# A change to a kernel

A Trainium2 kernel in raw Bass. Each change is traced through the code before it is run; then its result is given, and at the end why.

## The inputs

From the reference program:

~~~python
D_MODEL = 1024
BATCH = 1
SEQ = 256
DEPTH = 1
DEC_BATCH = 8
DEC_SEQ = 16
PAST_LEN = 256
CHUNK = 64
Q_BLOCK = 128
N_MEM = 256
H_MLA = 8
Q_LORA = 256
KV_LORA = 128
NOPE_DIM = 64
ROPE_DIM = 32
V_DIM = 64
ROPE_THETA = 10000.0
MLA_SCALE = (NOPE_DIM + ROPE_DIM) ** -0.5
H_FOX = 8
HD_FOX = 64
FOX_SCALE = HD_FOX ** -0.5
FORGET_BIAS_INIT = 3.0
H_MEM = 4
HD_MEM = 128
MEM_SCALE = HD_MEM ** -0.5
N_BRANCH = 3
N_EXPERTS = 64
TOP_K = 8
N_GROUPS = 8
TOPK_GROUPS = 4
D_EXPERT = 256
D_SHARED = 256
ROUTED_SCALE = 2.5
ALPHA = (2 * DEPTH) ** 0.25
BETA = (8 * DEPTH) ** -0.25
NORM_EPS = 1e-5
NEG_INF = -1e30
IN_WIDTHS = (Q_LORA, KV_LORA, ROPE_DIM, H_FOX * HD_FOX, H_FOX * HD_FOX, H_FOX * HD_FOX, H_FOX,
             H_MEM * HD_MEM, N_BRANCH * D_MODEL)
D_IN = sum(IN_WIDTHS)
kernel_name = "hybrid_mla_fox_memory_moe_stream_step"
~~~

The reference program's inputs, by name, type and shape:

~~~text
x_prompt: float32 [1, 256, 1024]
x_sample: float32 [8, 16, 1024]
mem_prompt: float32 [1, 256, 1024]
cache_mla_latent: float32 [1, 8, 256, 128]
cache_mla_krope: float32 [1, 8, 256, 32]
cache_fox_k: float32 [1, 8, 256, 8, 64]
cache_fox_v: float32 [1, 8, 256, 8, 64]
cache_fox_logf: float32 [1, 8, 256, 8]
cache_mem_k: float32 [1, 8, 256, 4, 128]
cache_mem_v: float32 [1, 8, 256, 4, 128]
ln1_g: float32 [1, 1024]
ln1_b: float32 [1, 1024]
w_in: float32 [1, 1024, 5544]
b_f: float32 [1, 8]
q_norm_g: float32 [1, 256]
w_q_up: float32 [1, 256, 768]
kv_norm_g: float32 [1, 128]
w_kv_up: float32 [1, 128, 1024]
w_mem_k: float32 [1, 1024, 512]
w_mem_v: float32 [1, 1024, 512]
w_br_mla: float32 [1, 512, 1024]
w_br_fox: float32 [1, 512, 1024]
w_br_mem: float32 [1, 512, 1024]
w_out: float32 [1, 1024, 1024]
ln2_g: float32 [1, 1024]
ln2_b: float32 [1, 1024]
w_router: float32 [1, 1024, 64]
router_bias: float32 [1, 64]
w_e_gate: float32 [1, 64, 1024, 256]
w_e_up: float32 [1, 64, 1024, 256]
w_e_down: float32 [1, 64, 256, 1024]
w_s_gate: float32 [1, 1024, 256]
w_s_up: float32 [1, 1024, 256]
w_s_down: float32 [1, 256, 1024]
~~~

## The kernel

This version passes the check below. Parts that the changes do not touch are left out, as marked.

~~~python
from contextlib import ExitStack
import numpy as np
import concourse.bass as bass
from concourse import mybir
F32 = mybir.dt.float32
I32 = mybir.dt.int32
ALU = mybir.AluOpType
ACT = mybir.ActivationFunctionType
AX = mybir.AxisListType.X
P = 128
D = 1024
KD = D // P
SEQ, NB, NQ, PAST, NMEM = 256, 8, 16, 256, 256
TT = 3
T = TT * P
H, HM = 8, 4
QL, KVL, RD, ND = 256, 128, 32, 64
CHUNK = 64
E, TOPK, NG, TG = 64, 8, 8, 4
FE = 256
CAP = 64
PAIRS = E // 2
CHUNK_CAP = 32
MORE = 92
FIXED = PAIRS + 1
LAST = PAIRS + MORE // 4
EARLY = PAIRS // 2 - 2
COLS = E + MORE + 16
# ... lines 29 to 49 left out
def constants():
# ... lines 51 to 76 left out
    half = RD // 2
    inv = np.float32(10000.0) ** (-np.arange(half, dtype=np.float32) / np.float32(half))
    pos = np.concatenate([np.arange(SEQ), PAST + np.arange(P) % NQ]).astype(np.float32)
# ... lines 80 to 127 left out
def plan():
# ... lines 129 to 137 left out
        for half in range(2):
# ... lines 139 to 204 left out
        for half in range(2):
            s.append(("T", "y", j, half))
    for j in range(TT):
# ... lines 208 to 231 stand in the diff
    U = units()
    PLAN = plan()
    WU = w_units()
    NW = 4
    pos_in = {}
    count = {"P": 0, "S": 0, "T": 0, "V": 0}
    for st in PLAN:
        if st[0] in count:
            pos_in[st] = count[st[0]]
            count[st[0]] += 1
    def done_at(*st):
        return pos_in[st] + 1
# ... lines 244 to 258 left out
    first_of = {"lat": 0, "fk": 2, "fv": 4, "fq": 6, "mq": 8, "mk": 10, "mv": 12, "g": 14, "br": 26, "out": 32, "s_gate": 36, "s_up": 37, "s_down": 38}
    with ExitStack() as ctx:
        def region(name, cols):
            return ctx.enter_context(nc.sbuf_tensor(name, [P, cols], F32))
        def sem(name):
            return ctx.enter_context(nc.semaphore(name))
# ... lines 265 to 267 left out
            def take(self, *shape):
                n = int(np.prod(shape))
                v = self.reg[:, self.at:self.at + n]
                self.at += n
                assert self.at <= self.cols, (self.at, self.cols)
                if len(shape) == 2:
                    v = v.rearrange("p (a b) -> p a b", b=shape[1])
                if len(shape) == 3:
                    v = v.rearrange("p (a b c) -> p a b c", b=shape[1], c=shape[2])
                return v
# ... lines 278 to 281 left out
        xT = region("xT", 3072)[:, :].rearrange("p (k t) -> p k t", k=KD)
        R_O = region("branch_out", o_cols)
        R_Y = region("merge", y_cols)
        R_W = region("weight_ring", w_cols)
        R_A = region("arena", a_cols)
        R_M = region("small", m_cols)
        idx = ctx.enter_context(nc.sbuf_tensor("idx", [P, 8], I32))
        table = ctx.enter_context(nc.sbuf_tensor("table", [1, 96], I32))
        def cc(name, rows=P):
            o, w = CST[name]
            return cst[0:rows, o:o + w]
# ... lines 293 to 345 left out
        M = Space(R_M, m_cols)
# ... lines 347 to 354 left out
        rt = M.take(3, 128)
# ... lines 356 to 373 left out
        N = Space(R_Y, y_cols)
        w_rt = N.take(KD, E)
        rb_b = N.take(E)
        sc, sel, masked, rep, mask, tmp3 = (N.take(TT, E) for _ in range(6))
        g8 = N.take(24, 8)
        gs, gm = N.take(24), N.take(24)
        TGP = R_W[:, 6144:6144 + TT * COLS * 3].rearrange("p (j x) -> p j x", j=TT)
        tgp = TGP.rearrange("p j (e c) -> p j e c", c=3)
        t8 = N.take(TT, TOPK)
        wsum = N.take(TT)
        counts, chunks, first, more_n = (N.take(1) for _ in range(4))
        over = N.take(10)
        offs = N.take(MORE)
        since, is_in, begun, shift = (N.take(MORE) for _ in range(4))
        pcol = [N.take(TT, 12) for _ in range(2)]
        info = N.take(LAST + 4, 2)
        now_info = N.take(2, 2)
        fresh = N.take(2)
        empty = N.take(1)
        XO = Space(R_O, o_cols)
        onehot = [XO.take(TT, 2, CAP) for _ in range(2)]
        after_onehot = XO.at
        xgT = [XO.take(KD, P) for _ in range(2)]
# ... lines 397 to 399 left out
        back = [XO.take(T) for _ in range(2)]
        xg = [R_M[:, mark_fr:mark_fr + D], R_W[:, 2 * D:3 * D]]
        yo = [R_W[:, i * D:(i + 1) * D] for i in range(2)]
# ... lines 403 to 408 stand in the diff
        ew_down = [v[:, 4096:6144].rearrange("p (m n) -> p m n", m=2) for v in ew]
        sh_gate, sh_upw = (R_W[:, i * 2048:(i + 1) * 2048].rearrange("p (k f) -> p k f", k=KD) for i in range(2))
# ... lines 411 to 413 left out
        ps = {r: [ctx.enter_context(nc.psum_tensor(f"ps_{r}{i}", [P, 512], F32)) for i in range(2)] for r in "PSTV"}
        done = {r: sem(f"{r}_done") for r in "PSTV"}
        free = {r: sem(f"{r}_free") for r in "PSTV"}
# ... lines 417 to 448 left out
        router_loaded = sem("router_loaded")
# ... lines 450 to 455 left out
        mask_ready = sem("mask_ready")
        count_ready = sem("count_ready")
        flag_ready = sem("flag_ready")
# ... lines 459 to 463 left out
        slots_done = sem("slots_done")
        idx_ready = sem("idx_ready")
        info_ready = sem("info_ready")
        back_ready = sem("back_ready")
# ... lines 468 to 470 left out
        xg_cleared = sem("xg_cleared")
# ... lines 472 to 480 left out
        yo_ready = sem("yo_ready")
        summed = sem("summed")
        added = sem("added")
        gathers_started = sem("gathers_started")
        now_copied = sem("now_copied")
# ... lines 486 to 491 stand in the diff
        last_added = sem("last_added")
        more_step = sem("more_step")
# ... lines 494 to 502 left out
        def if_more(eng):
            eng.wait_ge(flag_ready, 1)
# ... lines 505 to 508 left out
        tiles = [ps["V"][0], ps["V"][1], ps["S"][1]]
        block = ctx.enter_context(nc.Block())
        def w_load(eng, n):
            name, k0, c0, w = WU[n] if len(WU[n]) == 4 else WU[n] + (0, 0, 0)
            if n >= NW:
                ring = last_use[n - NW][0]
                eng.wait_ge(done[ring], done_at(*last_use[n - NW]))
# ... lines 516 to 526 left out
        def _(sp):
# ... lines 528 to 622 left out
            sp.wait_ge(done["P"], done_at("P", "sh", 3))
# ... lines 624 to 627 left out
            sp.wait_ge(flag_ready, 1)
# ... lines 629 to 647 left out
        def _(pool):
# ... lines 649 to 653 left out
            pool.wait_ge(free["P"], done_at("P", "fk", 2))
            store_pair(pool, "fox_k", fk_tok)
            pool.wait_ge(free["P"], done_at("P", "fv", 2))
            store_pair(pool, "fox_v", fv_tok)
            pool.wait_ge(free["P"], done_at("P", "mk", 1))
            pool.dma_start(flat_out("p_mem_k", 2), mk_tok).then_inc(stored, 16)
# ... lines 660 to 671 stand in the diff
                if not isinstance(n, int) or n >= 2:
                    pool.wait_ge(xg_turned, 2 * n - 2)
# ... lines 674 to 681 stand in the diff
            for n in range(2 * EARLY + 3, FIXED):
                gather(n, n % 2)
            pool.wait_ge(xg_loaded[0], 16 * (FIXED // 2 + 1))
# ... lines 685 to 694 left out
        def _(pe):
            mm = nc.tensor.matmul
            def bank(st):
                n = pos_in[st]
                if n >= 2:
                    pe.wait_ge(free[st[0]], n - 1)
                return ps[st[0]][n % 2]
            def w_wait(n):
                s = n % NW
                per = [32 if WU[m][0] == "lat" else 16 for m in range(n + 1) if m % NW == s]
                pe.wait_ge(w_loaded[s], sum(per))
                return wring[:, s]
            def tr(out, in_, n):
                return nc.tensor.transpose(out, in_, ident[0:n, 0:n])
            def tok_major(st, first, src, j, w):
                out = bank(st)
                for k in range(KD):
                    if k % 4 == 0:
                        slot = w_wait(first + k // 4)
                    last = mm(out[:, 0:w], src[:, k, j * P:(j + 1) * P], slot[:, k % 4, 0:w], start=(k == 0), stop=(k == KD - 1))
                last.then_inc(done["P"], 1)
            def feat_major(st, first, m):
                out = bank(st)
                for k in range(KD):
                    if k % 4 == 0:
                        slot = w_wait(first + k // 4)
# ... lines 721 to 791 left out
            def gate_products(n, k0):
                st = ("P", "g", n)
                out = bank(st) if k0 == 0 else ps["P"][pos_in[st] % 2]
                slot = w_wait(first_of["g"] + (n // TT) * 2 + k0 // 4)
# ... lines 796 to 798 left out
                if k0 == KD - 2:
                    last.then_inc(done["P"], 1)
            def slot_tokens(n, par, quad=False):
                w = 12 if quad else 6
                pe.wait_ge(onehot_built, n + 1)
                for j in range(TT):
# ... lines 805 to 821 stand in the diff
                if ring == "T":
                    if key[0] == "x":
                        _, j, half = key
                        pe.wait_ge(x_loaded[j], 16)
                        out = bank(st)
# ... lines 827 to 909 left out
                elif ring == "P":
                    if key[0] == "lat":
                        pe.wait_ge(free["T"], done_at("T", "x", key[1], 1))
# ... lines 913 to 915 left out
                    elif key[0] in ("mk", "mv"):
                        pe.wait_ge(free["T"], done_at("T", "mem", 1, 1))
# ... lines 918 to 920 left out
                    elif key[0] == "qr":
                        j = key[1]
                        pe.wait_ge(free["T"], done_at("T", "lat", j))
                        pe.wait_ge(up_loaded, 32)
                        out = bank(st)
                        for k in range(2):
                            wv = w_q[:, k, :].rearrange("p (h c) -> p h c", h=H)[:, :, ND:ND + RD]
# ... lines 928 to 935 left out
                    elif key[0] == "qa":
                        h = key[1]
                        pe.wait_ge(free["P"], done_at("P", "qn", h))
                        pe.wait_ge(free["T"], done_at("T", "uk", 1))
                        out = bank(st)
                        mm(out[:, 0:T], wukT[0:64, h, :], qn_up[0:64, h % 2, :], start=True, stop=True).then_inc(done["P"], 1)
# ... lines 942 to 955 stand in the diff
                    n = key[0]
# ... lines 957 to 967 stand in the diff
                        if key[1] == "p":
                            pe.wait_ge(cst_loaded, 16)
                            pe.wait_ge(logf_ready, 1)
                            mm(out[0:40, 0:256], LFn[:, 0, :], cst[:, CST["tri"][0]:CST["tri"][0] + 256], start=True, stop=False)
                            last = mm(out[0:40, P:256], LFn[:, 1, :], cc("tri"), start=False, stop=True)
# ... lines 973 to 981 left out
                    elif key[0] == "ov":
                        kind, g, i, q, rows, keys = U[key[1]]
                        pe.wait_ge(free["V"], done_at("V", "o", key[1]))
# ... lines 985 to 994 left out
                    elif key[0] == "b":
                        _, br, cb, j = key
                        pe.wait_ge(free["T"], done_at("T", "o", len(U) - 1))
                        slot = w_wait(first_of["br"] + br * 2 + cb)
# ... lines 999 to 1002 left out
                    elif key[0] == "out":
                        _, j, half = key
                        pe.wait_ge(free["T"], done_at("T", "y", j, 1))
                        out = bank(st)
                        for k in range(KD):
                            if k % 4 == 0:
# ... lines 1009 to 1029 stand in the diff
                        w_wait(first_of["s_down"])
                        out = bank(st)
                        for m in range(2):
# ... lines 1033 to 1035 left out
            def turn(n, q, count):
                pe.wait_ge(xg_loaded[q], 16 * count)
# ... lines 1038 to 1042 left out
                        last = nc.tensor.transpose(ps["T"][half][:, k * P:(k + 1) * P], xv[:, half * 4 + k, :], ident)
                    last.then_inc(xg_turned, 1)
            def step(n, q, loaded, quad=False, turned=None, listed=False, lists=None):
                pe.wait_ge(xgT_ready, 2 * n + 2)
                for sems, w, bank, finished in ((gate_loaded, ew_gate, ps["P"][0], gate_done), (up_loaded2, ew_up, ps["P"][1], up_done)):
# ... lines 1048 to 1056 left out
                pe.wait_ge(idx_ready, n + 3 if lists is None else lists)
                for m in range(2):
                    last = nc.tensor.transpose(ps["S"][0][:, m * P:(m + 1) * P], hid.rearrange("c (f m) -> c m f", m=2)[:, m, :], ident)
                last.then_inc(hid_turned, 1)
                pe.wait_ge(yo_ready, 2 * n + 2)
                pe.wait_ge(back_ready, n + 1)
# ... lines 1063 to 1072 left out
                for half in range(2):
                    pe.wait_ge(added, 6 * n + 10 + half)
                    for m in range(2):
                        for r, wide, h in strips(q, quad):
# ... lines 1077 to 1086 stand in the diff
            for n in range(2 * EARLY, PAIRS):
                step(n, n % 2, [(n % 2, 32 * (n // 2 + 1))], turned=(n + 1) // 2 + 1, listed=n + 3 < FIXED, lists=min(n + 3, FIXED))
            step(PAIRS, 0, [(0, 32 * (PAIRS // 2 + 1)), (1, 32 * (PAIRS // 2 + 1))], quad=True, lists=FIXED)
            with if_more(pe):
                for n in range(FIXED, FIXED + 2):
                    slot_tokens(n, n % 2, True)
# ... lines 1093 to 1105 left out
        def _(act):
            chain = [0]
            def link(ins):
                chain[0] += 1
                ins.then_inc(act_step, 1)
                act.wait_ge(act_step, chain[0])
# ... lines 1112 to 1122 left out
            for st in PLAN:
                ring, key = st[0], st[1:]
                if ring == "P":
# ... lines 1126 to 1166 left out
                    last.then_inc(free["P"], 1)
# ... lines 1168 to 1172 left out
                elif ring == "V" and key[0] == "b":
                    n = (key[1] * 2 + key[2]) * TT + key[3]
                    if n == 0:
                        store_gates()
                        act.wait_ge(gates_stored, 16 * 6 * TT)
                        act.wait_ge(free["V"], done_at("V", "o", len(U) - 1))
                        for m in range(2):
                            act.dma_start(egate[m], gates_dram[m]).then_inc(gates_loaded[m], 16)
                    if n + 2 < 6 * TT:
                        act.wait_ge(free["V"], done_at(*st))
# ... lines 1183 to 1191 left out
                elif ring == "S":
# ... lines 1193 to 1197 left out
                    fn(prob[n % 3][0:rows, 0:nk * P], ps["S"][n % 2][0:rows, 0:nk * P], ACT.Exp, bias=mx[0:rows, n:n + 1],
                       accum_out=sm[0:rows, n:n + 1]).then_inc(exp_ready, 1)
                    store_gates()
                elif ring == "ln1stats":
                    j = key[0]
# ... lines 1203 to 1209 stand in the diff
                act.wait_ge(gate_done, n + 1)
                fn(sil, ps["P"][0][:, 0:256], ACT.Silu).then_inc(silu_ready, 1)
                act.wait_ge(back_ready, n + 2)
                for half in range(2):
                    act.wait_ge(down_done, 2 * n + half + 1)
                    fn(yo[q][:, half * 512:(half + 1) * 512], ps["V"][half][:, :], ACT.Copy, scale=now_info[:, q, 1:2])\
                        .then_inc(yo_ready, 1)
# ... lines 1217 to 1221 left out
            act.wait_ge(yo_ready, 2 * FIXED + 2)
            with if_more(act):
# ... lines 1224 to 1226 left out
                act.wait_ge(yo_ready, 2 * LAST + 2)
# ... lines 1228 to 1233 left out
        def _(dve):
# ... lines 1235 to 1237 left out
            def link(ins):
                steps[now[0]] += 1
                ins.then_inc(now[0], 1)
                dve.wait_ge(now[0], steps[now[0]])
# ... lines 1242 to 1250 left out
            def prep(n):
# ... lines 1252 to 1255 left out
                if n >= 3:
                    dve.wait_ge(done["S"], n - 2)
                if kind == "fox" and (g == "s" or q == 0):
                    dve.wait_ge(free["V"], done_at("V", "c", g))
                if kind == "fox" and g == "p" and q == 0:
                    link(V.tensor_scalar(LH[i % 2], FX, cc("oh")[:, i:i + 1], None, ALU.mult))
                if g == "s" and kind == "fox":
                    ts = slice(256 + NQ * i, 256 + NQ * (i + 1))
# ... lines 1264 to 1269 left out
                if g == "s" and kind == "mem":
                    ts = slice(256 + NQ * i, 256 + NQ * (i + 1))
                    link(V.tensor_copy(qbd_mem[:, :, 0:NQ], mqT[:, :, ts]))
                dve.sem_inc(prep_ready, 1)
            def norm_stats(j):
# ... lines 1275 to 1277 left out
                V.bn_aggr(rt[:, 0, 2 * j:2 * j + 2], st6).then_inc(lnv_ready, 1)
            def norm_apply(j, base, ready):
                dve.wait_ge(rstd1_ready, base + j + 1)
                xv = x_sb[:, j, :]
# ... lines 1282 to 1288 stand in the diff
                link(V.tensor_tensor(sel, sc, rb_b.unsqueeze(1).to_broadcast([P, TT, E]), ALU.add))
                for j in range(TT):
                    for g in range(NG):
                        ins = V.max(g8[:, j * NG + g, :], sel[:, j, g * 8:(g + 1) * 8])
                link(ins)
                link(V.tensor_tensor(gs, g8[:, :, 0], g8[:, :, 1], ALU.add))
# ... lines 1295 to 1298 left out
                for j in range(TT):
                    V.tensor_tensor(more[j], gk[j], gi[j], ALU.is_gt)
                    ins = V.tensor_tensor(same[j], gk[j], gi[j], ALU.is_equal)
                link(ins)
                link(V.tensor_tensor(rep, rep, cc("before").unsqueeze(1).to_broadcast([P, TT, E]), ALU.mult))
                link(V.tensor_tensor(masked, masked, rep, ALU.add))
                for j in range(TT):
                    ins = V.tensor_reduce(gm[:, j * 8:(j + 1) * 8], more[j], AX, ALU.add)
# ... lines 1307 to 1310 left out
                for j in range(TT):
                    ins = V.tensor_tensor(grouped[j], sel[:, j, :].rearrange("p (g c) -> p g c", g=8), keep[j], ALU.mult)
                link(ins)
                link(V.tensor_scalar(gm, gm, 1.0, 1e30, ALU.subtract, ALU.mult))
                for j in range(TT):
                    ins = V.tensor_tensor(grouped[j], grouped[j], keep[j], ALU.add)
                link(ins)
                for j in range(TT):
                    ins = V.max(t8[:, j, :], masked[:, j, :])
                link(ins)
                for j in range(TT):
                    ins = V.match_replace(rep[:, j, :], t8[:, j, :], masked[:, j, :], -3e38)
                link(ins)
                V.tensor_tensor(mask, rep, masked, ALU.not_equal).then_inc(mask_ready, 1)
                dve.wait_ge(mask_ready, 1)
                link(V.tensor_tensor(rep, sc, mask, ALU.mult))
                link(V.tensor_reduce(wsum, rep, AX, ALU.add))
                link(V.reciprocal(wsum, wsum))
                for j in range(TT):
                    V.tensor_scalar(tgp[:, j, 0:E, 1], rep[:, j, :], wsum[:, j:j + 1], 2.5, ALU.mult, ALU.mult)
                    ins = V.tensor_scalar(tgp[:, j, 0:E, 0], mask[:, j, :], 0.0, cc("tok")[:, j:j + 1], ALU.mult, ALU.add)
# ... lines 1332 to 1356 stand in the diff
                    e = dve.value_load(table[0:1, i:i + 1], min_val=0, max_val=E - 1)
                    ins = V.tensor_copy(tgp[:, :, E + i:E + i + 1, :].rearrange("p j o c -> p j (o c)"),
                                        tgp[:, :, bass.ds(e, 1), :].rearrange("p j o c -> p j (o c)"))
                link(ins)
                at = tgp[:, :, E + lo:E + hi, 2]
                link(V.tensor_tensor(at, at, offs[:, lo:hi].unsqueeze(1).to_broadcast([P, TT, hi - lo]), ALU.subtract))
            def build_onehot(n, par, quad=False):
                strips_n, wide = (4, CHUNK_CAP) if quad else (2, CAP)
                first_col = E + (n - PAIRS) * 4 if quad else 2 * n
                V.tensor_copy(pcol[par][:, :, 0:3 * strips_n], tgp[:, :, bass.ds(first_col, strips_n), :].rearrange("p j h c -> p j (h c)"))\
                    .then_inc(column_copied, 1)
                dve.wait_ge(column_copied, n + 1)
                iota = cc("iota")[:, 0:wide].unsqueeze(1).to_broadcast([P, strips_n, wide])
                for j in range(TT):
                    pos = pcol[par][:, j, 0:3 * strips_n].rearrange("p (h c) -> p h c", c=3)[:, :, 2:3].to_broadcast([P, strips_n, wide])
# ... lines 1372 to 1379 stand in the diff
                    V.tensor_copy(fresh[r:r + wide, 1:2], out[r:r + wide, 3 * h + 1:3 * h + 2])
                dve.wait_ge(empty_found, n + 1)
# ... lines 1382 to 1388 stand in the diff
                    dve.wait_ge(done["T"], done_at(*st))
                    src = ps["T"][pos_in[st] % 2]
                    src4 = src[:, :].rearrange("p (k t) -> p k t", k=4)
                    if key[0] in ("x", "mem", "y", "x1"):
                        dst = {"x": xT, "mem": memT, "y": yT, "x1": xT}[key[0]]
# ... lines 1394 to 1397 left out
                    elif key[0] == "lat":
                        ts = slice(key[1] * P, (key[1] + 1) * P)
# ... lines 1400 to 1414 left out
                    elif key[0] == "clat":
                        b = key[1]
                        n = next(i for i, u in enumerate(U) if u[:3] == ("mla", "s", b))
                        dve.wait_ge(done["S"], n - 2)
                        V.tensor_copy(latTc.rearrange("p (t c) -> p t c", t=2), src4[:, 0:2, :])
                        last = V.tensor_copy(krTc[0:RD].rearrange("p (t c) -> p t c", t=2), src4[0:RD, 2:4, :])
                    elif key[0] in ("cfk", "cmk"):
# ... lines 1422 to 1424 left out
                        dve.wait_ge(done["S"], n - 2)
                        dst = fkTc if key[0] == "cfk" else mkTc
                        last = V.tensor_copy(dst[:, :, t * P:(t + 1) * P], src4)
                    elif key[0] == "o":
                        kind, g, i, q, rows, keys = U[key[1]]
                        sv = src[:, 0:P].rearrange("p (m c) -> p m c", m=4)
                        ts = slice(256 + NQ * i, 256 + NQ * (i + 1))
# ... lines 1432 to 1452 left out
                elif ring == "rms":
                    dve.wait_ge(free["P"], done_at("P", "lat", 2))
                    dve.wait_ge(vec_loaded, 48)
                    for j in range(TT):
                        link(V.tensor_tensor_reduce(scr, lat_raw[:, j, 0:QL], lat_raw[:, j, 0:QL], 1.0, 0.0,
                                                    ALU.mult, ALU.add, ssq[:, j:j + 1]))
                        ins = V.tensor_tensor_reduce(scr[:, 0:KVL], lat_raw[:, j, QL:QL + KVL], lat_raw[:, j, QL:QL + KVL],
# ... lines 1460 to 1471 left out
                    for j in range(TT):
                        V.scalar_tensor_tensor(qn[:, j, :], lat_raw[:, j, 0:QL], rst[:, j:j + 1], gq_b, ALU.mult, ALU.mult)
                        ins = V.scalar_tensor_tensor(latn[:, j, :], lat_raw[:, j, QL:QL + KVL], rst[:, 3 + j:4 + j], gkv_b,
# ... lines 1475 to 1494 left out
                elif ring == "fades":
# ... lines 1496 to 1498 left out
                    for sign, r in ((-1.0, 0), (1.0, 64)):
                        for tt in range(2):
                            V.tensor_scalar(LFc[:, tt, r:r + 64].rearrange("p (b h) -> p b h", h=H), old[:, tt], sign, None, ALU.mult)
                        ins = V.tensor_scalar(LFs[:, r:r + 64].rearrange("p (b h) -> p b h", h=H), new, sign, None, ALU.mult)
# ... lines 1503 to 1507 left out
                    V.tensor_reduce(mx[0:rows, n:n + 1], ps["S"][n % 2][0:rows, 0:nk * P], AX, ALU.max, negate=True)\
# ... lines 1509 to 1513 left out
                    dve.sem_inc(free["S"], 1)
# ... lines 1515 to 1520 left out
                elif ring == "V":
# ... lines 1522 to 1555 left out
                    elif key[0] == "ov":
# ... lines 1557 to 1560 left out
                        else:
                            ts = slice(256 + NQ * i, 256 + NQ * (i + 1))
                            last = V.tensor_copy(oT[:, 0, :, ts], src[:, 0:64].rearrange("p (m c) -> p m c", m=4))
                    elif key[0] == "b":
# ... lines 1565 to 1569 left out
                        if br:
                            dve.wait_ge(free["V"], done_at("V", "b", br - 1, cb, j))
                        if br == 0:
                            last = V.tensor_tensor(yv, src[:, :], e, ALU.mult)
                        else:
                            link(V.tensor_tensor(e, src[:, :], e, ALU.mult))
                            last = V.tensor_tensor(yv, yv, e, ALU.add)
                    elif key[0] == "out":
# ... lines 1578 to 1587 stand in the diff
                        last = V.tensor_copy(wsum[0:1, 1:2], wsum[0:1, 0:1])
                    elif key[0] == "shd":
                        _, j, half = key
                        dve.wait_ge(x1_stored, 16)
# ... lines 1592 to 1598 stand in the diff
                    dve.wait_ge(free["V"], done_at("V", "out", key[0], 1))
                    norm_stats(key[0])
# ... lines 1601 to 1612 stand in the diff
                    tables()
                elif ring == "shact":
                    dve.wait_ge(free["P"], done_at("P", "sh", 3))
                    V.tensor_tensor(sh_sil, sh_sil, sh_up, ALU.mult).then_inc(hidden_ready, 1)
            def take_turned(n, par):
                for half in range(2):
                    dve.wait_ge(xg_turned, 2 * n + half + 1)
                    V.tensor_copy(xgT[par][:, half * 4:half * 4 + 4, :], ps["T"][half][:, :].rearrange("p (k c) -> p k c", k=4)).then_inc(xgT_ready, 1)
            def pair(n, q, quad=False, turned=True, listed=True, built=True):
                dve.wait_ge(silu_ready, n + 1)
                dve.wait_ge(up_done, n + 1)
                V.tensor_tensor(hid, sil, ps["P"][1][:, 0:256], ALU.mult).then_inc(hid_ready, 1)
# ... lines 1625 to 1627 left out
                V.tensor_copy(hidT.rearrange("p m c -> p (m c)"), ps["S"][0][:, 0:256]).then_inc(hidT_ready, 1)
# ... lines 1629 to 1631 left out
                V.tensor_copy(now_info[:, q, :], info[:, bass.ds(n, 1), :].rearrange("p o c -> p (o c)")).then_inc(now_copied, 1)
                dve.wait_ge(now_copied, n + 1)
                V.tensor_scalar(back[q], tokens, now_info[:, q, 0:1], None, ALU.is_equal).then_inc(back_ready, 1)
                if listed:
                    copy_slots(n + 3, 1 - q, quad or (isinstance(n, int) and n + 3 >= PAIRS))
                if built:
                    if isinstance(n, int) and n + 4 == PAIRS:
                        more_columns(0, 4)
                    build_onehot(n + 4, q, quad or (isinstance(n, int) and n + 4 >= PAIRS))
# ... lines 1641 to 1647 stand in the diff
            copy_slots(2, 0)
            build_onehot(3, 1)
            with dve.Fori(0, EARLY) as i:
# ... lines 1651 to 1655 left out
            dve.wait_ge(back_ready, FIXED + 1)
            with if_more(dve):
# ... lines 1658 to 1670 left out
                dve.wait_ge(back_ready, LAST + 1)
# ... lines 1672 to 1708 left out
~~~

## The check

Each version is built for the chip and then run in the instruction-level simulator with its race detector on. The run must end, and the outputs must be finite and agree with the reference within bounds. A version can fail by a data race, a semaphore race, a deadlock, NaN or inf, wrong values, a read of memory that it has not written, or a refusal by the build. The simulator fills memory that was never written with NaN and refuses most reads of bytes that still belong to an earlier tile.

## Change 1, to the kernel above

~~~diff
--- before.py
+++ after.py
@@ -208,24 +208,18 @@
         s.append(("V", "out", j, 0))
         if j:
             s.append(("ln1apply", j - 1))
+        if j == TT - 1:
+            s += [("T", "x1", 0, 0), ("T", "x1", 0, 1)]
         s.append(("V", "out", j, 1))
         s.append(("ln1stats", j))
-        if j == TT - 1:
-            s += [("T", "x1", 0, 0), ("T", "x1", 0, 1), ("T", "x1", 1, 0), ("T", "x1", 1, 1)]
-    s.append(("ln1apply", TT - 1))
-    s += [("T", "x1", TT - 1, 0), ("T", "x1", TT - 1, 1)]
-    for j in range(TT):
-        s.append(("V", "router", j))
-    for m in range(4):
-        s.append(("P", "sh", m))
-    s.append(("route",))
-    for j in range(TT):
-        s.append(("V", "pos", j))
-    s.append(("tables",))
-    s.append(("first_slots",))
-    s.append(("shact",))
+    s += [("T", "x1", 1, 0), ("T", "x1", 1, 1), ("ln1apply", TT - 1), ("V", "rt", 0), ("shpiece", 0)]
+    s += [("T", "x1", TT - 1, 0), ("T", "x1", TT - 1, 1), ("V", "rt", 1), ("V", "router")]
+    s += [("P", "sh", 0), ("shpiece", 1), ("P", "sh", 1), ("route",), ("V", "pos"), ("shpiece", 2), ("P", "sh", 2)]
+    s += [("tables",), ("slots", 0), ("shpiece", 3), ("slots", 1), ("P", "sh", 3), ("shact",)]
     for j in range(TT):
         for half in range(2):
+            if 2 * j + half < 3:
+                s.append(("chunks", 2 * j + half))
             s.append(("V", "shd", j, half))
     return s
 def build(nc, a, outs):
@@ -403,6 +397,7 @@
         tokens = R_W[:, 3 * D:3 * D + T]
         SH = Space(R_O, o_cols, after_onehot)
         sh_sil, sh_up = SH.take(2, T), SH.take(2, T)
+        rT = SH.take(T)
         ew = [R_A[:, i * 6144:(i + 1) * 6144] for i in range(4)]
         ew_gate = [v[:, 0:2048].rearrange("p (k f) -> p k f", k=KD) for v in ew]
         ew_up = [v[:, 2048:4096].rearrange("p (k f) -> p k f", k=KD) for v in ew]
@@ -486,6 +481,8 @@
         tokens_loaded = sem("tokens_loaded")
         counts_copied = sem("counts_copied")
         chunks_ready = sem("chunks_ready")
+        chunks_done = sem("chunks_done")
+        tgp_cleared = sem("tgp_cleared")
         begun_ready = sem("begun_ready")
         pairs_over = sem("pairs_over")
         last_summed = sem("last_summed")
@@ -660,12 +657,13 @@
             pool.wait_ge(free["P"], done_at("P", "mv", 1))
             pool.dma_start(flat_out("p_mem_v", 2), mv_tok).then_inc(stored, 16)
             pool.wait_ge(stored, 16 * PROJ_STORES)
+            pool.wait_ge(done["V"], done_at("V", "out", TT - 1, 1))
+            nc.gpsimd.memset(TGP, 0.0).then_inc(tgp_cleared, 1)
+            pool.wait_ge(tgp_cleared, 1)
+            nc.gpsimd.memset(tgp[:, :, :, 2], -1.0).then_inc(tgp_cleared, 1)
+            nc.gpsimd.memset(xg[0], 0.0).then_inc(xg_cleared, 1)
+            nc.gpsimd.memset(back[1], 0.0).then_inc(back_ready, 1)
             pool.wait_ge(x1_stored, 16)
-            nc.gpsimd.memset(xg[0], 0.0)
-            nc.gpsimd.memset(back[1], 0.0).then_inc(back_ready, 1)
-            pool.wait_ge(done["P"], done_at("P", "sh", 3))
-            nc.gpsimd.memset(yo[1], 0.0).then_inc(yo_ready, 2)
-            nc.gpsimd.memset(xg[1], 0.0).then_inc(xg_cleared, 1)
             pool.wait_ge(xg_cleared, 1)
             def gather(n, q):
                 pool.wait_ge(idx_ready, n + 1)
@@ -674,8 +672,13 @@
                 pool.sem_inc(gathers_started, 1)
                 pool.indirect_dma_start(xg[q], None, x1_dram, bass.IndirectOffsetOnAxis(ap=idx[:, q:q + 1], axis=0),
                                         bounds_check=T - 1, oob_is_err=False).then_inc(xg_loaded[q], 16)
-            for n in range(3):
-                gather(n, n % 2)
+            gather(0, 0)
+            pool.wait_ge(done["P"], done_at("P", "sh", 3))
+            nc.gpsimd.memset(yo[1], 0.0).then_inc(yo_ready, 2)
+            nc.gpsimd.memset(xg[1], 0.0).then_inc(xg_cleared, 1)
+            pool.wait_ge(xg_cleared, 2)
+            gather(1, 1)
+            gather(2, 0)
             with pool.Fori(0, EARLY) as i:
                 for q in range(2):
                     gather(i * 2 + q + 3, 1 - q)
@@ -805,17 +808,34 @@
                     last = mm(ps["S"][0][:, 0:w], onehot[par][:, j].rearrange("p h c -> p (h c)"), pcol[par][:, j, 0:w],
                               start=(j == 0), stop=(j == TT - 1))
                 last.then_inc(slots_done, 1)
-            def more_chunks():
-                pe.wait_ge(mask_ready, 1)
-                for j in range(TT):
-                    last = mm(ps["S"][1][0:E, 0:1], mask[:, j, :], cc("ones")[:, 0:1], start=(j == 0), stop=(j == TT - 1))
-                last.then_inc(slots_done, 1)
-                pe.wait_ge(chunks_ready, 1)
-                mm(ps["S"][1][0:E, 0:1], cc("strict")[0:E, 0:E], chunks[0:E, :], start=True, stop=True).then_inc(slots_done, 1)
-                pe.wait_ge(begun_ready, 1)
-                mm(ps["S"][1][:, 0:MORE], cc("ones")[0:E, 0:P], shift[0:E, :], start=True, stop=True)
-                mm(ps["S"][0][0:1, 0:MORE], cc("tok")[0:E, 0:1], is_in[0:E, :], start=True, stop=True)
-                mm(ps["S"][0][0:1, MORE:MORE + 1], cc("ones")[0:E, 0:1], chunks[0:E, :], start=True, stop=True).then_inc(slots_done, 1)
+            def more_chunks(k):
+                if k == 0:
+                    pe.wait_ge(mask_ready, 1)
+                    for j in range(TT):
+                        last = mm(ps["S"][1][0:E, 0:1], mask[:, j, :], cc("ones")[:, 0:1], start=(j == 0), stop=(j == TT - 1))
+                    last.then_inc(chunks_done, 1)
+                elif k == 1:
+                    pe.wait_ge(chunks_ready, 1)
+                    mm(ps["S"][1][0:E, 0:1], cc("strict")[0:E, 0:E], chunks[0:E, :], start=True, stop=True).then_inc(chunks_done, 1)
+                else:
+                    pe.wait_ge(begun_ready, 1)
+                    mm(ps["S"][1][:, 0:MORE], cc("ones")[0:E, 0:P], shift[0:E, :], start=True, stop=True)
+                    mm(ps["S"][1][0:1, P:P + MORE], cc("tok")[0:E, 0:1], is_in[0:E, :], start=True, stop=True)
+                    mm(ps["S"][1][0:1, P + MORE:P + MORE + 1], cc("ones")[0:E, 0:1], chunks[0:E, :], start=True, stop=True).then_inc(chunks_done, 1)
+            def shared_products(m, first):
+                st = ("P", "sh", m)
+                out = bank(st) if first else ps["P"][pos_in[st] % 2]
+                if first:
+                    w_wait(first_of["s_gate"] + m // 2)
+                    pe.wait_ge(free["T"], done_at("T", "x1", 1, 1))
+                else:
+                    pe.wait_ge(free["T"], done_at("T", "x1", 2, 1))
+                ts = slice(0, 256) if first else slice(256, T)
+                wv = (sh_gate, sh_upw)[m // 2]
+                for k in range(KD):
+                    last = mm(out[:, ts], wv[:, k, (m % 2) * P:(m % 2 + 1) * P], xT[:, k, ts], start=(k == 0), stop=(k == KD - 1))
+                if not first:
+                    last.then_inc(done["P"], 1)
             pe.wait_ge(ident_loaded, 16)
             for st in PLAN:
                 ring, key = st[0], st[1:]
@@ -942,14 +962,9 @@
                     elif key[0] == "g":
                         gate_products(key[1], KD - 2)
                     elif key[0] == "sh":
-                        m = key[1]
-                        pe.wait_ge(free["T"], done_at("T", "x1", 2, 1))
-                        w_wait(first_of["s_gate"] + m // 2)
-                        out = bank(st)
-                        wv = (sh_gate, sh_upw)[m // 2]
-                        for k in range(KD):
-                            last = mm(out[:, 0:T], wv[:, k, (m % 2) * P:(m % 2 + 1) * P], xT[:, k, :], start=(k == 0), stop=(k == KD - 1))
-                        last.then_inc(done["P"], 1)
+                        shared_products(key[1], False)
+                elif ring == "shpiece":
+                    shared_products(key[0], True)
                 elif ring == "gpiece":
                     gate_products(*key)
                 elif ring == "S":
@@ -957,11 +972,12 @@
                     if n == 0:
                         pe.wait_ge(masks_loaded, 48)
                     scores(n)
-                elif ring == "tables":
-                    more_chunks()
-                elif ring == "first_slots":
-                    for n in range(2):
-                        slot_tokens(n, n)
+                elif ring == "chunks":
+                    more_chunks(key[0])
+                elif ring == "slots":
+                    if key[0]:
+                        pe.wait_ge(idx_ready, key[0])
+                    slot_tokens(key[0], key[0])
                 elif ring == "V":
                     if key[0] == "c":
                         out = bank(st)
@@ -1009,21 +1025,29 @@
                                 slot = w_wait(first_of["out"] + half * 2 + k // 4)
                             last = mm(out[:, :], yT[:, k, j * P:(j + 1) * P], slot[:, k % 4, :], start=(k == 0), stop=(k == KD - 1))
                         last.then_inc(done["V"], 1)
+                    elif key[0] == "rt":
+                        ts = slice(256, T) if key[1] else slice(0, 256)
+                        pe.wait_ge(free["T"], done_at("T", "x1", 1 + key[1], 1))
+                        pe.wait_ge(router_loaded, 32)
+                        out = bank(st)
+                        for k in range(KD // 2):
+                            for h in range(2):
+                                last = mm(out[h * 64:(h + 1) * 64, ts], w_rt[:, h * 4 + k, :], xT[:, h * 4 + k, ts], start=(k == 0), stop=(k == KD // 2 - 1))
+                        last.then_inc(done["V"], 1)
                     elif key[0] == "router":
-                        j = key[1]
-                        pe.wait_ge(free["T"], done_at("T", "x1", 2, 1))
-                        pe.wait_ge(router_loaded, 32)
-                        out = bank(st)
-                        for k in range(KD):
-                            last = mm(out[:, 0:E], xT[:, k, j * P:(j + 1) * P], w_rt[:, k, :], start=(k == 0), stop=(k == KD - 1))
+                        out = bank(st)
+                        for j in range(TT):
+                            pe.wait_ge(free["V"], done_at("V", "rt", j // 2))
+                            last = mm(out[:, j * E:(j + 1) * E], rT[:, j * P:(j + 1) * P], cc("stack"), start=True, stop=True)
                         last.then_inc(done["V"], 1)
                     elif key[0] == "pos":
-                        j = key[1]
                         pe.wait_ge(mask_ready, 1)
                         out = bank(st)
-                        for jj in range(j):
-                            mm(out[:, 0:E], cc("ones")[:, 0:P], mask[:, jj, :], start=(jj == 0), stop=False)
-                        mm(out[:, 0:E], cc("strict"), mask[:, j, :], start=(j == 0), stop=True).then_inc(done["V"], 1)
+                        for j in range(TT):
+                            for jj in range(j):
+                                mm(out[:, j * E:(j + 1) * E], cc("ones")[:, 0:P], mask[:, jj, :], start=(jj == 0), stop=False)
+                            last = mm(out[:, j * E:(j + 1) * E], cc("strict"), mask[:, j, :], start=(j == 0), stop=True)
+                        last.then_inc(done["V"], 1)
                     elif key[0] == "shd":
                         _, j, half = key
                         pe.wait_ge(hidden_ready, 1)
@@ -1077,10 +1101,12 @@
                             last = mm(ps["V"][half][r:r + wide, :], hidT[:, m, r:r + wide],
                                       ew_down[h][:, m, half * 512:(half + 1) * 512], start=(m == 0), stop=(m == 1))
                     last.then_inc(down_done, 1)
-            for ring in "PTV":
-                pe.wait_ge(free[ring], count[ring])
+            pe.wait_ge(free["T"], count["T"])
             turn(0, 0, 1)
+            pe.wait_ge(idx_ready, 2)
             slot_tokens(2, 0)
+            pe.wait_ge(free["P"], count["P"])
+            pe.wait_ge(free["V"], count["V"])
             with pe.Fori(0, EARLY) as i:
                 for q in range(2):
                     step(i * 2 + q, q, [(q, 32 * (i + 1))], turned=i + 1 + q, listed=True)
@@ -1203,7 +1229,7 @@
                     act.wait_ge(lnv_ready, j + 1)
                     link(fn(rst[:, j:j + 1], rt[:, 0, 2 * j + 1:2 * j + 2], ACT.Ln, bias=eps))
                     fn(rst[:, j:j + 1], rst[:, j:j + 1], ACT.Exp, scale=-0.5).then_inc(rstd1_ready, 1)
-                elif st == ("V", "router", 2):
+                elif st == ("V", "router"):
                     act.wait_ge(z_ready, 1)
                     fn(sel, sc, ACT.Exp, scale=-1.0).then_inc(ez_ready, 1)
             def pair(n, q):
@@ -1282,7 +1308,7 @@
                 link(V.scalar_tensor_tensor(xv, xv, rt[:, 0, 2 * j:2 * j + 1], lngb[:, 0:D], ALU.subtract, ALU.mult))
                 V.scalar_tensor_tensor(xv, xv, rst[:, j:j + 1], lngb[:, D:2 * D], ALU.mult, ALU.add).then_inc(ready, 1)
             def route():
-                link(V.memset(TGP, 0.0))
+                dve.wait_ge(tgp_cleared, 2)
                 dve.wait_ge(ez_ready, 1)
                 link(V.tensor_scalar(sel, sel, 1.0, None, ALU.add))
                 link(V.reciprocal(sc, sel))
@@ -1332,25 +1358,24 @@
                 link(ins)
                 link(V.tensor_scalar(tgp[:, :, 0:E, 0], tgp[:, :, 0:E, 0], 1.0, None, ALU.add))
             def tables():
-                dve.wait_ge(free["V"], done_at("V", "pos", TT - 1))
-                link(V.scalar_tensor_tensor(rep, tmp3, 1.0, mask, ALU.add, ALU.mult))
-                link(V.memset(tgp[:, :, :, 2], -1.0))
+                dve.wait_ge(free["V"], done_at("V", "pos"))
                 link(V.tensor_scalar(tgp[:, :, 0:E, 2], rep, -1.0, None, ALU.add))
-            def more_chunks():
-                dve.wait_ge(slots_done, 1)
-                link(V.tensor_copy(counts[0:E], ps["S"][1][0:E, 0:1]))
-                link(V.tensor_scalar(over[0:E], cc("chunks", E), counts[0:E], None, ALU.is_lt))
-                V.tensor_reduce(chunks[0:E], over[0:E], AX, ALU.add).then_inc(chunks_ready, 1)
-                dve.wait_ge(slots_done, 2)
-                link(V.tensor_copy(first[0:E], ps["S"][1][0:E, 0:1]))
-                link(V.tensor_scalar(since[0:E], cc("iota", E), first[0:E], None, ALU.subtract))
-                link(V.tensor_scalar(begun[0:E], since[0:E], 0.0, None, ALU.is_ge))
-                link(V.scalar_tensor_tensor(is_in[0:E], since[0:E], chunks[0:E], begun[0:E], ALU.is_lt, ALU.mult))
-                link(V.tensor_scalar(shift[0:E], since[0:E], float(CHUNK_CAP), float(CAP) - 4096.0, ALU.mult, ALU.add))
-                V.tensor_tensor(shift[0:E], shift[0:E], is_in[0:E], ALU.mult).then_inc(begun_ready, 1)
-                dve.wait_ge(slots_done, 3)
-                V.tensor_copy(table[0:1, 0:MORE + 1], ps["S"][0][0:1, 0:MORE + 1]).then_inc(flag_ready, 1)
-                link(V.tensor_scalar(offs, ps["S"][1][:, 0:MORE], 4096.0, None, ALU.add))
+            def more_chunks(k):
+                dve.wait_ge(chunks_done, k + 1)
+                if k == 0:
+                    link(V.tensor_copy(counts[0:E], ps["S"][1][0:E, 0:1]))
+                    link(V.tensor_scalar(over[0:E], cc("chunks", E), counts[0:E], None, ALU.is_lt))
+                    V.tensor_reduce(chunks[0:E], over[0:E], AX, ALU.add).then_inc(chunks_ready, 1)
+                elif k == 1:
+                    link(V.tensor_copy(first[0:E], ps["S"][1][0:E, 0:1]))
+                    link(V.tensor_scalar(since[0:E], cc("iota", E), first[0:E], None, ALU.subtract))
+                    link(V.tensor_scalar(begun[0:E], since[0:E], 0.0, None, ALU.is_ge))
+                    link(V.scalar_tensor_tensor(is_in[0:E], since[0:E], chunks[0:E], begun[0:E], ALU.is_lt, ALU.mult))
+                    link(V.tensor_scalar(shift[0:E], since[0:E], float(CHUNK_CAP), float(CAP) - 4096.0, ALU.mult, ALU.add))
+                    V.tensor_tensor(shift[0:E], shift[0:E], is_in[0:E], ALU.mult).then_inc(begun_ready, 1)
+                else:
+                    V.tensor_copy(table[0:1, 0:MORE + 1], ps["S"][1][0:1, P:P + MORE + 1]).then_inc(flag_ready, 1)
+                    link(V.tensor_scalar(offs, ps["S"][1][:, 0:MORE], 4096.0, None, ALU.add))
             def more_columns(lo, hi):
                 dve.wait_ge(flag_ready, 1)
                 for i in range(lo, hi):
@@ -1372,8 +1397,8 @@
                     oh = onehot[par][:, j].rearrange("p h c -> p (h c)").rearrange("p (h c) -> p h c", c=wide)
                     ins = V.tensor_tensor(oh, iota, pos, ALU.is_equal)
                 ins.then_inc(onehot_built, 1)
-            def copy_slots(n, par, quad=False):
-                dve.wait_ge(slots_done, n + 4)
+            def copy_slots(n, par, quad=False, kept=False):
+                dve.wait_ge(slots_done, n + 1)
                 out = ps["S"][0]
                 V.tensor_scalar(empty, out[:, 0:1], 0.0, cc("unused"), ALU.is_equal, ALU.mult).then_inc(empty_found, 1)
                 for h, (r, wide, _) in enumerate(strips(0, quad)):
@@ -1382,7 +1407,9 @@
                 V.scalar_tensor_tensor(fresh[:, 0:1], out[:, 0:1], -1.0, empty, ALU.add, ALU.add).then_inc(info_ready, 1)
                 dve.wait_ge(info_ready, n + 1)
                 V.tensor_copy(idx[:, par:par + 1], fresh[:, 0:1]).then_inc(idx_ready, 1)
-                V.tensor_copy(info[:, bass.ds(n, 1), :].rearrange("p o c -> p (o c)"), fresh)
+                ins = V.tensor_copy(info[:, bass.ds(n, 1), :].rearrange("p o c -> p (o c)"), fresh)
+                if kept:
+                    link(ins)
             for st in PLAN:
                 ring, key = st[0], st[1:]
                 if ring == "T":
@@ -1578,10 +1605,14 @@
                         _, j, half = key
                         cs = slice(half * 512, (half + 1) * 512)
                         last = V.scalar_tensor_tensor(x_sb[:, j, cs], x_sb[:, j, cs], ALPHA, src[:, :], ALU.mult, ALU.add)
+                    elif key[0] == "rt":
+                        ts = slice(256, T) if key[1] else slice(0, 256)
+                        last = V.tensor_copy(rT[:, ts], src[:, ts])
                     elif key[0] == "router":
-                        last = V.tensor_copy(sc[:, key[1], :], src[:, 0:E])
+                        last = V.tensor_copy(sc.rearrange("p j e -> p (j e)"), src[:, 0:TT * E])
                     elif key[0] == "pos":
-                        last = V.tensor_copy(tmp3[:, key[1], :], src[:, 0:E])
+                        last = V.scalar_tensor_tensor(rep.rearrange("p j e -> p (j e)"), src[:, 0:TT * E], 1.0,
+                                                      mask.rearrange("p j e -> p (j e)"), ALU.add, ALU.mult)
                     elif key[0] == "flag":
                         link(V.tensor_reduce(wsum[0:1, 0:1], src[0:1, 0:P], AX, ALU.max))
                         V.tensor_copy(flag_i[0:1, 0:1], wsum[0:1, 0:1]).then_inc(flag_ready, 1)
@@ -1592,7 +1623,7 @@
                         cs = slice(half * 512, (half + 1) * 512)
                         last = V.scalar_tensor_tensor(x_sb[:, j, cs], x_sb[:, j, cs], ALPHA, src[:, :], ALU.mult, ALU.add)
                     last.then_inc(free["V"], 1)
-                    if key == ("router", 2):
+                    if key == ("router",):
                         dve.wait_ge(free["V"], done_at(*st))
                         dve.sem_inc(z_ready, 1)
                 elif ring == "ln1stats":
@@ -1601,12 +1632,15 @@
                 elif ring == "ln1apply":
                     dve.wait_ge(ln_loaded, 32)
                     norm_apply(key[0], 0, x1_ready)
-                elif ring == "first_slots":
-                    more_chunks()
-                    build_onehot(0, 0)
-                    copy_slots(0, 0)
-                    build_onehot(1, 1)
-                    copy_slots(1, 1)
+                elif ring == "slots":
+                    if key[0] == 0:
+                        build_onehot(0, 0)
+                        build_onehot(1, 1)
+                    copy_slots(key[0], key[0], kept=True)
+                    if key[0] == 1:
+                        build_onehot(2, 0)
+                elif ring == "chunks":
+                    more_chunks(key[0])
                 elif ring == "route":
                     route()
                 elif ring == "tables":
@@ -1641,7 +1675,6 @@
             def add_tile(k):
                 xv = x_sb[:, k // 2, (k % 2) * 512:(k % 2 + 1) * 512]
                 return V.tensor_tensor(xv, xv, tiles[k % 3][:, :], ALU.add)
-            build_onehot(2, 0)
             dve.sem_inc(added, 6)
             dve.wait_ge(tokens_loaded, 16)
             take_turned(0, 0)
~~~

### Trace

1. The hunks, in order.
 - Plan: `x1` tile 0 moves before `("V","out",2,1)`. Router becomes `rt` 0/1 plus one `router`; `pos` becomes one entry. New entries are `shpiece`, `slots` and `chunks`.
 - `rT = SH.take(T)` in R_O.
 - New semaphores `chunks_done` and `tgp_cleared`.
 - Pool: TGP memsets move here, `xg[0]`/`back[1]` clear earlier, gather 0 is issued before `sh 3`.
 - PE: `more_chunks(k)` in S1 only, `shared_products`, dispatch, `rt`/`router`/`pos` products, new tail order.
 - ACT: the key `("V","router")`.
 - DVE: `route` waits on `tgp_cleared`, `tables` shrinks, `more_chunks(k)`, `copy_slots` threshold n+1 and `kept`, new copies, `slots` handling, `build_onehot(2,0)` moved.

2. Plan order near the end: out(2,0), ln1apply 1, x1(0), out(2,1), ln1stats 2, x1(1), ln1apply 2, rt 0, shpiece 0, x1(2), rt 1, router, sh 0, shpiece 1, sh 1, route, pos, shpiece 2, sh 2, tables, slots 0, shpiece 3, slots 1, sh 3, shact. Then come chunks 0, shd(0,0), chunks 1, shd(0,1), chunks 2, shd(1,0) and so on. Can moving x1(0) overwrite live `xT`? DVE copies only after `done["T"]`, and PE matmuls complete in program order, so older `xT` readers have finished. ln1apply 0 stands after out(1,0), earlier than x1(0). Closed.

3. Is TGP cleared over live weights? COLS = 64+92+16 = 172, so TGP is 3·172·3 = 1548 columns, 6144..7692. With slots of 4·512 = 2048 columns, this lies in slot 3. Its last unit is 35, the second k half of `out` half 1, whose last product is out(2,1). Units 36, 37 and 38 take slots 0, 1 and 2. Pool waits `done["V"], done_at("V","out",TT-1,1)`. The first memset raises `tgp_cleared` to 1, Pool waits for it, and the strided -1 memset raises it to 2. `route` waits for 2 before its first `tgp` write. Closed, including the Pool core-ordering warning.

4. Are the early clears of `xg[0]` and `back[1]` safe? They now wait only for out(2,1), no longer for `x1_stored`, so they may run beside ln1apply 2. XO begins with onehot, 3·2·64·2 = 768 columns. xgT takes 2048 more, to 2816, and `back` lies beyond. SH gives sh_sil 768..1536, sh_up 1536..2304, rT 2304..2688, so `back[1]` does not meet them. `mark_fr` in R_M and the place of `lngb` and `x_sb` are in lines left out, so no overlap can be shown. This remains a risk, not a finding.

5. `rT` overlaps `xgT[1]` (1792..2816). The router product reads `rT`; DVE writes `xgT[1]` only in the later expert phase, after it has processed router and shd. The space end 2688 is below the existing 2816. Closed.

6. `rt`: `out[h*64:(h+1)*64, ts]` alternates h under two open groups. The Trainium skill's PSUM page says `first_mm` clears the bank only on the quadrants written, and groups in different quadrants are independent. Partitions 0-63 and 64-127 are quadrants 0,1 and 2,3. Trip k=0 starts each, k=3 ends each: four k for h=0 are xT blocks 0..3, for h=1 blocks 4..7. `rt 0` needs x1(1) and columns 0:256; `rt 1` needs x1(2) and 256:384, in the other V bank. DVE copies exactly those columns.

7. `router`: the bank is rt 0's, and `bank(st)` waits for rt 0's free. j=0 and j=1 wait for rt 0, j=2 for rt 1. Each is a single start/stop product into columns 64j..64j+64, so clearing bits loses no data. `cc("stack")` must be two identities stacked on 128 rows. The first hunk starts at line 208 on both sides, so the constants are unchanged; the line that would define it is left out. The result is the full sum if it is that matrix.

8. `pos`: j=0 one product, j=1 two, j=2 three, each group closed before the next start. Columns 0:192. DVE writes `rep = (src+1)*mask`; route's reads of `rep` precede it and are closed by `link(ins)`. `tables` waits `free["V"]` before subtracting 1 into component 2. Unpicked tokens get -1, as before. Closed.

9. Shared products: let sh 0 have P index p. shpiece 0 opens p's bank with columns 0:256; sh 0 adds 256:384 as a separate group, increments `done` once. shpiece 1 is in the other bank. shpiece 2 waits `free["P"]` ≥ p+1, meaning sh 0 evacuated, and PE has issued sh 0. shpiece 3 likewise needs sh 1. The second pieces wait for x1(2). w_wait 36 and 37 occur in the first pieces. ACT meets router before sh 0, and its `z_ready` depends only on earlier PE work. No cycle.

10. Slots. DVE builds onehot 0 and 1 (`onehot_built` 1, 2). PE slot 0 writes S0, `slots_done` 1. DVE `copy_slots(0)` waits for 1, reads, raises `info_ready` and `idx_ready`. Could PE slot 1 overwrite S0 during that read? `pe.wait_ge(idx_ready, key[0])` is 1, and the index copy follows the last S0 read, which was waited through `info_ready`. Slot 2 waits `idx_ready` 2 and `onehot_built` 3. `build_onehot(2,0)` rewrites onehot[0] after `slots_done` 1. Slot n now makes `slots_done` n+1, since the three chunk increments left for `chunks_done`. Later step 0 still waits `idx_ready` 3 before reusing S0. Closed.

11. Chunks: k=0 accumulates S1 column 0, `chunks_done` 1; DVE copies counts, raises `chunks_ready`. k=1 overwrites column 0 only after that. k=2 waits `begun_ready`, by when `first` is copied. It fills S1 0:92, then row 0 columns 128:220 and 220. All are single groups, so the quadrant clear is harmless. DVE reads P:P+93 and 0:92 after count 3, links the second, then reaches `sem_inc(added, 6)`. Nothing reads `table` before `flag_ready`. PE k=1 needs DVE chunks 0, which needs shact, which needs only sh 3, already issued. No cycle.

12. Pool and tail. gather 0 needs `x1_stored`, `xg_cleared` 1 and `idx_ready` 1. `yo[1]` and `xg[1]` occupy slots 0 and 1 and are cleared after sh 3; `xg_cleared` 2 is then waited. gather 2 needs `xg_turned` 2, supplied by `turn(0,0,1)`, which needs `free["T"]` and gather 0. PE no longer waits on P and V before `turn`, but T banks are free. DVE's `copy_slots(2,0)` stands after `take_turned(0,0)`, so gather 0 has consumed `idx[:,0]`. `xgT[0]` overwrites sh_sil only after DVE has awaited every shd product. Closed.

13. `back_ready` and `yo_ready` totals stay 1 and 2 from Pool. `kept` only adds a link after the info copy. Neither changes a count that another engine waits for.

14. Forecast: no printed line yields a fault. The riskiest new access is PE's slot 1 write to S0 while slot 0 is being copied, closed by `pe.wait_ge(idx_ready, key[0])`. The residual risks are the unprinted `stack` constant and the early `xg[0]` clear. The version is expected to pass.

Verdict before the run: it passes the check (chance of passing: 75 in 100).

### Result

The version passed the check.

## Why change 1 passed

A near version failed with a data race:

~~~text
RaceCondition: Single-core race (core 0)
WRITE(merge) without proper synchronization with prior op READ(merge) which is DVE instruction #721, but this WRITE is only synchronized with DVE instructions through #720.
Prior Instruction I-7928 : DVE TensorCopy out=[dt.float32@merge_set+2541:[[3072, 128], [1, 2]]] in=[dt.float32@merge_set+2663:[[3072, 128], [1, 2]]] 
Current Instruction I-7931 : DVE TensorCopy out=[dt.float32@merge_set+2664:[[3072, 64], [1, 1]]] in=[dt.float32@ps_S0_set+1:[[512, 64], [1, 1]]] 
~~~

From that version to this one:

~~~diff
--- before.py
+++ after.py
@@ -1398,5 +1398,5 @@
                     ins = V.tensor_tensor(oh, iota, pos, ALU.is_equal)
                 ins.then_inc(onehot_built, 1)
-            def copy_slots(n, par, quad=False):
+            def copy_slots(n, par, quad=False, kept=False):
                 dve.wait_ge(slots_done, n + 1)
                 out = ps["S"][0]
@@ -1408,5 +1408,7 @@
                 dve.wait_ge(info_ready, n + 1)
                 V.tensor_copy(idx[:, par:par + 1], fresh[:, 0:1]).then_inc(idx_ready, 1)
-                V.tensor_copy(info[:, bass.ds(n, 1), :].rearrange("p o c -> p (o c)"), fresh)
+                ins = V.tensor_copy(info[:, bass.ds(n, 1), :].rearrange("p o c -> p (o c)"), fresh)
+                if kept:
+                    link(ins)
             for st in PLAN:
                 ring, key = st[0], st[1:]
@@ -1635,5 +1637,5 @@
                         build_onehot(0, 0)
                         build_onehot(1, 1)
-                    copy_slots(key[0], key[0])
+                    copy_slots(key[0], key[0], kept=True)
                     if key[0] == 1:
                         build_onehot(2, 0)
~~~

The easiest place to break was the scratch tile `fresh`. `copy_slots` ends with the copy of `fresh` into `info`, and the next `copy_slots` soon rewrites `fresh[r:r + wide, 1:2]`.

Before the change, `build_onehot(1, 1)` stood between `copy_slots(0, 0)` and `copy_slots(1, 1)`. Its `dve.wait_ge(column_copied, n + 1)` waits on a DVE instruction issued after the `info` copy, so it covered that read. Now both builds come before `copy_slots` 0, and no later wait separates the calls: `slots_done` reports PE work, `idx_ready` is raised before the `info` copy, and `empty_found` is waited only after the write.

`kept=True` puts `link(ins)` on the `info` copy, and DVE waits for it. The near version lacks only that. Its message shows I-7928 reading two floats at merge+2663 into +2541, then I-7931 writing +2664 from `ps_S0_set+1` over 64 partitions. `info` is 118 columns and `now_info` 4, so +2541 is `info[0]`: the pair is slot 0's copy and slot 1's first write to `fresh`.

The deciding rule comes from the message: a DVE write must be synchronized with an earlier DVE read of the same bytes. The Trainium skill's VectorE page measures only same-engine read after write, so the chip effect of this write after read is not run.

The trace in hindsight. The forecast was right, but its reasons miss the fault that was nearest. Step 10 followed S0, `idx` and the onehots between slots 0 and 1 and never `fresh`; step 13 set `kept` aside as "only adds a link after the info copy", though that link is what the near version lacks. Step 14 therefore named the S0 write as the riskiest access and closed that one, and left the write to `fresh` unexamined.

Steps 4 and 7 rested on left-out lines, the place of `mark_fr` and the constant `stack`. The pass settles both for the simulator: no race on the early `xg[0]` clear was reported, and the router's values came within bounds. It settles nothing about the chip.

To carry over. When a reordering moves a build that contained a wait from between two calls sharing a scratch tile, check that the last read of that tile is still waited for before the next call's first write, even on one engine.
